# A change to a kernel

A Trainium2 kernel in raw Bass. Each change is traced through the code before it is run; then its result is given, and at the end why.

## The inputs

From the reference program:

~~~python
D_MODEL = 1024
BATCH = 1
SEQ = 256
DEPTH = 2
CHUNK = 64
Q_BLOCK = 128
RMS_EPS = 1e-6
FOX_HEADS = 4
FOX_HEAD_DIM = 64
DSA_HEADS = 4
DSA_HEAD_DIM = 64
DSA_KV_RANK = 128
IDX_HEADS = 8
IDX_HEAD_DIM = 32
IDX_TOPK = 256
RWKV_HEADS = 8
RWKV_HEAD_DIM = 64
RWKV_W_LORA = 64
RWKV_A_LORA = 64
RWKV_V_LORA = 32
RWKV_G_LORA = 128
RWKV_LN_EPS = 64e-5
FOX_W = FOX_HEADS * FOX_HEAD_DIM
DSA_W = DSA_HEADS * DSA_HEAD_DIM
RWKV_W = RWKV_HEADS * RWKV_HEAD_DIM
N_BRANCH = 3
GATE_W = N_BRANCH * D_MODEL
D_FF_DENSE = 2816
N_EXPERTS = 8
TOP_K_EXPERTS = 2
D_FF_EXPERT = 3584
FOX_COLS = (FOX_W, FOX_W, FOX_W, FOX_HEADS)
DSA_COLS = (DSA_W, DSA_KV_RANK, IDX_HEADS * IDX_HEAD_DIM, IDX_HEAD_DIM, IDX_HEADS)
RWKV_COLS = (RWKV_W, RWKV_W, RWKV_W, RWKV_W_LORA, RWKV_A_LORA, RWKV_G_LORA)
FOX_IN = sum(FOX_COLS)
DSA_IN = sum(DSA_COLS)
RWKV_IN = sum(RWKV_COLS)
D_IN = FOX_IN + DSA_IN + RWKV_IN + GATE_W
kernel_name = "hybrid_fox_dsa_rwkv7_moe_trunk"
~~~

The reference program's inputs, by name, type and shape:

~~~text
x: float32 [1, 256, 1024]
w_in: float32 [2, 1024, 6316]
b_gate: float32 [2, 3072]
g_mix: float32 [2, 1024]
fox_f_bias: float32 [2, 4]
dsa_kv_norm: float32 [2, 128]
dsa_w_uk: float32 [2, 4, 64, 128]
dsa_w_uv: float32 [2, 4, 128, 64]
rwkv_mu: float32 [2, 1792]
rwkv_w0: float32 [2, 512]
rwkv_w_up: float32 [2, 64, 512]
rwkv_a0: float32 [2, 512]
rwkv_a_up: float32 [2, 64, 512]
rwkv_g_up: float32 [2, 128, 512]
rwkv_k_k: float32 [2, 512]
rwkv_k_a: float32 [2, 512]
rwkv_r_k: float32 [2, 8, 64]
rwkv_ln_g: float32 [2, 512]
rwkv_ln_b: float32 [2, 512]
vres_down: float32 [1, 1024, 32]
vres_mu: float32 [1, 32]
vres_up: float32 [1, 32, 512]
vres_v0: float32 [1, 512]
p_fox: float32 [2, 256, 1024]
p_dsa: float32 [2, 256, 1024]
p_rwkv: float32 [2, 512, 1024]
w_out: float32 [2, 1024, 1024]
g_ffn: float32 [2, 1024]
ffn_w_gate: float32 [1, 1024, 2816]
ffn_w_up: float32 [1, 1024, 2816]
ffn_w_down: float32 [1, 2816, 1024]
router_w: float32 [1, 1024, 8]
router_b: float32 [1, 8]
moe_w_gate: float32 [1, 8, 1024, 3584]
moe_w_up: float32 [1, 8, 1024, 3584]
moe_w_down: float32 [1, 8, 3584, 1024]
g_final: float32 [1024]
~~~

## The kernel

This version passes the check below. Parts that the changes do not touch are left out, as marked.

~~~python
from contextlib import ExitStack
import concourse.bass as bass
from concourse import mybir
F32 = mybir.dt.float32
I32 = mybir.dt.int32
ALU = mybir.AluOpType
ACT = mybir.ActivationFunctionType
AX = mybir.AxisListType.X
PE_ENGINE = mybir.EngineType.PE
P = 128
D = 1024
KD = D // P
# ... lines 13 to 31 left out
NE = 8
FFE = 3584
NIT = 10
NPOS = 2 * NIT
LN_EPS = 64e-5
DECAY = 0.6065306597126334
# ... lines 38 to 42 left out
GROUPS = (NG, SCAP // 32)
NSLOT = sum(GROUPS)
NMAIN = NE // 2
HALVES = ((0, 512), (2048, 384))
NLOAD = 24
# ... lines 48 to 50 left out
FIN = (2, 5, 7, 0, 1, 4, 3, 6)
NSMALL = 17
def trunk(nc, a, out):
    ctx = ExitStack()
    with ctx:
# ... lines 56 to 93 left out
        tab = place("tab", [1, NPOS + 2], dt=I32)
# ... lines 95 to 98 left out
        cst = place("cst", [P, 8])
        junk = place("junk", [P, 1])
        tokr = place("tokr", [P, NT])
        fsq = place("fsq", [P, NT, 4])
        frs = place("frs", [P, NT])
# ... lines 104 to 125 left out
        grow = place("grow", [P, D], h0)
# ... lines 127 to 129 left out
        NS, NSE = 3, 8
# ... lines 131 to 206 left out
        xt = place("xt", [P, NT, D], r1)
# ... lines 208 to 210 left out
        ht = place("ht", [P, NT, D], mask0)
        xg = place("xg", [P, NG, KD, 32], lora0 + 4 * 2 * NG * 512)
        Ys = place("Ys", [P, NG, 256], norm0)
        assert mask0 + 4 * NT * D <= mask1 and norm0 + 4 * NG * 256 <= lora0
        E = overlay(moe0 + 4 * KD * 384 + 2048, end, [("SpT", [P, NG, T]), ("Sl", [P, NT, CAP]), ("Sp", [P, NT, NG, 4, 32]),
                                ("lg", [P, NT, NE]), ("mr", [P, NT, NE]), ("sl", [P, NT, NE]),
                                ("eqr", [P, NT, NE]), ("nr", [P, 4]),
                                ("gt", [P, NT, NE]), ("ex", [P, NT, NE]), ("pos", [P, NT, NE]),
                                ("tot", [P, NE]), ("ekey", [P, NE]), ("rank", [P, NE]),
                                ("small", [P, NE]), ("place2", [P, NE]), ("over", [P, NE]), ("extra", [P, NE]),
                                ("cb", [P, NE]), ("first", [P, NE]), ("capx", [P, NE]), ("count", [1, 2]),
                                ("eid", [P, NPOS]), ("base", [P, NPOS]),
                                ("posI", [P, NT, NPOS]), ("gateI", [P, NT, NPOS])])
        (SpT, Sl, Sp, lg, mr, sl, eqr, nr, gt, ex, pos) = (E[n] for n in (
            "SpT", "Sl", "Sp", "lg", "mr", "sl", "eqr", "nr", "gt", "ex", "pos"))
        H = overlay(h0 + 4 * KD * 384, ring0, [("beats", [P, NE, NE]), ("oh", [P, NPOS, NE]), ("ohx", [P, NPOS, NE]),
                                      ("ohf", [P, NPOS, NE]), ("pr", [P, NT, NPOS, NE])])
        beats, oh, ohx, ohf, pr = (H[n] for n in ("beats", "oh", "ohx", "ohf", "pr"))
        (tot, ekey, rank, small, place2, over, extra, cb, first, capx, count) = (E[n] for n in (
            "tot", "ekey", "rank", "small", "place2", "over", "extra", "cb", "first", "capx", "count"))
# ... lines 231 to 233 left out
        aT = [place(f"aT{g}", [P, 16, 32], at) for g, at in enumerate(
            (h0 + 4 * KD * 384, h0 + 4 * KD * 384 + 2048, moe0 + 4 * KD * 384))]
        banks = [ctx.enter_context(nc.psum_tensor(f"bank{i}", [P, 512], F32)) for i in range(8)]
        def sem(name):
            return ctx.enter_context(nc.semaphore(name))
        S = {n: sem(n) for n in (
            "consts", "rows_in", "gmix_in", "gmix", "tok_std", "tok_inv", "diag", "x_in", "smallw_in", "vecs", "sq_ready", "std_ready", "h_ready",
            "x_ready", "squares", "added", "fox_z", "fox_e", "fox_l", "fox_F", "max_ready", "exp_ready", "p_ready",
            "css", "cstd", "cn_ready", "sel_ready", "shift_ready", "k_ready", "tanh_ready", "masks", "amasks", "w_zero",
            "cum_ready", "ksq", "kinv", "kk_ready", "rk_ready", "exps_ready", "ar_ready", "ginv",
            "v_ready", "lo_ready", "t_first", "ti_ready", "t_copied", "x_copied", "gn_ready", "gsq", "gstd", "o_ready", "merged",
# ... lines 245 to 251 stand in the diff
        spare_full = [sem(f"spare_full{i}") for i in range(2)]
        bank_full = [sem(f"bank_full{i}") for i in range(8)]
        bank_done = [sem(f"bank_done{i}") for i in range(8)]
        def need(eng, name, value):
            assert value > 0
            eng.wait_ge(S[name], value)
        def stepper(eng, name):
            n = [0]
            def step(ins):
                ins.then_inc(S[name], 1)
                n[0] += 1
            def sync():
                if n[0]:
                    eng.wait_ge(S[name], n[0])
# ... lines 266 to 270 left out
        def open_bank(pe, name, b=None):
# ... lines 272 to 278 left out
            return banks[b]
        def close_bank(ins, name):
            ins.then_inc(bank_full[filling[name][0]], 1)
        def take(eng, name):
            b, n = filling[name]
            eng.wait_ge(bank_full[b], n)
            return banks[b]
# ... lines 286 to 291 left out
        loads = [0] * NSE
# ... lines 293 to 304 left out
        def ring_at(n):
            return (n + NS) % NSE
        def early(i, n):
            if n in SPARE[i]:
                k = SPARE[i][n]
                return spare[k], spare_full[k], 16 * (sum(list(SPARE[m].values()).count(k) for m in range(i))
                                                      + sum(SPARE[i].get(m) == k for m in range(n + 1)))
            q = RUN.index(NLOAD * i + n)
            si = ring_at(q)
            return slots[si], slot_full[si], 16 * (loads[si] + q // NSE + 1)
        def later_at(n):
            return ring_at(len(RUN) + n)
        early_loads = [sum(ring_at(q) == si for q in range(len(RUN))) for si in range(NSE)]
        w_in = a["w_in"]
        def c3(t, k, n):
            return t[:, 0:k * n].rearrange("p (k n) -> p k n", k=k)
# ... lines 321 to 324 left out
        def quarters(w, m):
            kind, c = MATS[m]
            if kind == "down":
                x_ = min(2, (FF - 512 * c) // 256)
                t = c3(w, 2 * x_, D)
                return [t[:, x_ * j:x_ * j + x_, 512 * i:512 * i + 512] for i, j in ((0, 0), (0, 1), (1, 0), (1, 1))]
            mh = min(256, (FF - 512 * c) // 2)
            t = c3(w, KD, 2 * mh)
            return [t[:, 4 * j:4 * j + 4, mh * i:mh * i + mh] for i, j in ((0, 0), (0, 1), (1, 0), (1, 1))]
        def mixes(m):
            kind, c = MATS[m]
            n = 512 if kind == "down" else min(256, (FF - 512 * c) // 2)
# ... lines 337 to 340 left out
        MATS = [(w, c) for c in range(NCH) for w in ("gate", "up")]
# ... lines 342 to 348 left out
        def _(pe):
# ... lines 350 to 367 left out
            def norm(n):
                if n:
                    b = open_bank(pe, f"st{n}")
                    for i, (kh, tt) in enumerate(QUADS):
                        pe.wait_ge(S["squares"], 4 * n + i + 1)
                        for k in range(4 * kh, 4 * kh + 4):
                            ins = mm(b[:, tt:tt + 1], nsq2[:, k, tt * P:(tt + 1) * P], ones[:, 0:1],
                                     start=i == 0 and k == 4 * kh, stop=i == 3 and k == 4 * kh + 3,
                                     skip_group_check=True)
                    close_bank(ins, f"st{n}")
            def token_sums(b, src, ks, first, last):
                for k in ks:
                    for tt in range(NT):
                        ins = mm(b[:, tt:tt + 1], src[:, k, tt * P:(tt + 1) * P], ones[:, 0:1],
                                 start=first and k == ks[0] and tt == 0, stop=last and k == ks[-1],
                                 skip_group_check=True)
# ... lines 384 to 388 left out
            def first_pair(name, w, n):
                b = v2(open_bank(pe, name))
                ks = (4, 5, 6, 7, 0, 1, 2, 3) if n else range(KD)
                for i, k in enumerate(ks):
                    if i in (0, 4):
                        pe.wait_ge(S["xr_ready"], (11 + i // 4) if n else 2 + i // 2)
# ... lines 395 to 421 left out
            for l in range(DEPTH):
# ... lines 423 to 627 left out
                for tt in range(NT):
                    b = v4(open_bank(pe, f"{l}vt{tt}"))
                    for j in range(4):
                        src = (mx[:, 8 + j] if l else vf[:, j])[:, tt * P:(tt + 1) * P]
# ... lines 632 to 716 left out
                def filler():
                    nm, src, off, g, j = fill.pop(0)
# ... lines 719 to 749 left out
                for c in range(NC):
# ... lines 751 to 770 left out
                    if c < NC - 1:
# ... lines 772 to 778 left out
                        for j in range(4):
                            for u in range(2):
                                ins = mm(bz[hs(u), j * HD:(j + 1) * HD], bt[hs(q), tt, head(u, j)],
                                         SA[hs(q), tt, col(u, j)], start=False, stop=j == 3,
                                         skip_group_check=True)
# ... lines 784 to 898 left out
                if l == 0:
# ... lines 900 to 928 left out
                    def plain(n, between=None):
# ... lines 930 to 932 left out
                        if n == 0:
                            pe.wait_ge(S["xr_ready"], 6)
                        block_of(o[:, 0], a11, lambda k: t[:, k, 0:P])
                        if n == 0:
                            between()
                            pe.wait_ge(S["xr_ready"], 8)
                        close_bank(block_of(o[:, 1], a12, lambda k: t[:, 4 + k, 0:P]), f"dm{n}b0")
                    def mixed_first(n):
# ... lines 941 to 943 left out
                        pe.wait_ge(S["mix_ready"], 4 * n + 4)
                        pe.wait_ge(S["h_ready"], KD + 4)
                        block_of(o3[:, 1], s4, lambda k: h[:, 4 + k, P:T])
                        pe.wait_ge(S["hd_ready"], 2)
# ... lines 948 to 950 left out
                        pe.wait_ge(S["hd_ready"], 3)
                        close_bank(block_of(bank7(n, 1)[:, 0], s2, lambda k: hd[:, 0, k, :]), f"dm{n}b1")
                        pe.wait_ge(S["hd_ready"], 4)
                        close_bank(block_of(o3[:, 0], a22, lambda k: hd[:, 2, k, :]), f"dm{n}b3")
                    def mixed(n):
# ... lines 956 to 959 left out
                        pe.wait_ge(S["mix_ready"], 4 * n + 3)
# ... lines 961 to 965 left out
                        pe.wait_ge(S["mix_ready"], 4 * n + 4)
# ... lines 967 to 979 left out
                    for n in range(NGU, len(MATS)):
# ... lines 981 to 984 left out
                        final = n == len(MATS) - 1
                        pe.wait_ge(S["hid_mix"], 4 * (c + 1))
                        def product(i, w, rhs):
# ... lines 988 to 993 left out
                            for r in range(4):
                                for k in range(x_):
                                    ins = mm(v4(banks[i])[:, r, :], w[:, k, r * P:r * P + P], rhs[:, k, :],
                                             start=new and r == 0 and k == 0, stop=final and r == 3 and k == x_ - 1,
                                             skip_group_check=True)
# ... lines 999 to 1005 left out
                        pe.wait_ge(S["mix_ready"], 4 * n + 3)
# ... lines 1007 to 1012 left out
                        pe.wait_ge(S["mix_ready"], 4 * n + 4)
                        ins = product(6, s4, hall[:, hi, P:T])
                        if not final:
                            ins.then_inc(S["dense_used"], 1)
# ... lines 1017 to 1023 left out
            def hold_clock(n):
                for i in range(n):
                    mm(banks[filling["1xo3"][0]][:, 0:T], ident[:, :], x[:, i, :], start=True, stop=True)
# ... lines 1027 to 1030 left out
            mm(b[:, 0:2 * NE].rearrange("p (t e) -> p t e", t=NT), upto[:, :], sl[:, :, :],
               start=True, stop=False, skip_group_check=True)
            mm(b[:, NE:3 * NE].rearrange("p (t e) -> p t e", t=NT), ones[:, :],
               sl[:, 0:1, :].broadcast_to([P, NT, NE]), start=False, stop=False, skip_group_check=True)
            close_bank(mm(b[:, 2 * NE:3 * NE], ones[:, :], sl[:, 1, :], start=False, stop=True,
                          skip_group_check=True), "cn")
# ... lines 1037 to 1048 left out
            def gather(ng):
                for g in range(ng):
                    for tt in range(NT):
                        for p in range(4):
                            ins = mm(banks[g][32 * p:32 * p + 32, 0:256].rearrange("s (b c) -> s b c", c=32),
# ... lines 1054 to 1056 left out
            def scatter(ng):
                for j in range(2):
                    for g in range(ng):
                        for p in range(4):
                            ins = mm(v2(banks[SCAT[p]])[:, j, :], Ys[32 * p:32 * p + 32, g, j * P:(j + 1) * P],
                                     SpT[32 * p:32 * p + 32, g, :], start=g == 0, stop=g == ng - 1)
                            if j == 1 and g == ng - 1:
                                ins.then_inc(S["s_full"], 1)
            def token_rows(n):
                tt, p = n // 4, n % 4
                for k in range(2 * p, 2 * p + 2):
                    mm(banks[FIN[n]][:, (k % 2) * P:(k % 2) * P + P], x[:, k, tt * P:(tt + 1) * P], ident[:, :],
                       start=k % 2 == 0, stop=False, skip_group_check=True)
            def item(s, i, j, last=False, hint=False, first=False):
                ng, ahead, marked = GROUPS[s], GROUPS[1 - s], None
                half_at = (2 * NG * s, 2 * NG * s + ng)
                def slot(n):
                    if first:
                        room, full, count = early(2 * i + s, n)
                        pe.wait_ge(full, count)
                        return room
                    si, r = later_at(n), n // NSE
                    pe.wait_ge(slot_full[si], i * 96 + 16 * (loads[si] + early_loads[si] + 3 * s - 6 + r + 1))
                    return slots[si]
# ... lines 1081 to 1091 left out
                def project(full, n0, width, b0, free, between=None):
                    for q in range(4):
# ... lines 1094 to 1097 left out
                        w = c3(slot(n0 + q), 2, 4 * width)
                        for g in range(ng):
                            if q == 0 and free is not None:
                                free(g)
                            for kk in range(2):
                                k = 2 * q + kk
                                for p in range(4):
                                    o = banks[b0 + g][32 * p:32 * p + 32, 0:width]
                                    ins = mm(o.rearrange("s (q x) -> s q x", q=4), xg[:, g, k, :],
                                             rows_of(w[:, kk, :], p), start=k == 0, stop=k == KD - 1)
# ... lines 1108 to 1113 stand in the diff
                    for g in range(ng):
                        if q == 0:
                            pe.wait_ge(S["aT_done"], i * 10 + (half_at[half] + g + 1))
                            if half == 0 and g == 2 and j is not None:
                                added(4)
                        o = banks[7][:, 0:256] if g == 2 else banks[6][:, 256 * g:256 * g + 256]
                        for b in range(nb_):
                            for p in range(4):
                                ins = mm(o[32 * p:32 * p + 32, :], aT[g][:, nb_ * q + b, :],
                                         w[:, b, 256 * p:256 * p + 256],
                                         start=half == 0 and q == 0 and b == 0 and g != 1,
                                         stop=half == 1 and q == 3 and b == nb_ - 1, skip_group_check=True)
                        if half == 1 and q == 3 and g == 1 and ng > 2:
                            ins.then_inc(S["d_full"], 1)
                    ins.then_inc(S["slots_used"], 1)
                def selection_t(ng):
                    for g in range(ng):
                        o = banks[4][:, 0:256] if g == 2 else banks[3][:, 256 * g:256 * g + 256]
# ... lines 1132 to 1143 left out
                project("up_full", 4, 512, 3, None if j is None else up_bank)
                project("gate_full", 8, 384, 0, gate_bank_again)
                if last:
                    added(4)
                for q in range(4):
                    down(0, 12, q)
                    if last and q < 3:
# ... lines 1151 to 1157 stand in the diff
                    if last and q == 1:
                        token_rows(4)
                        token_rows(5)
                    if last and q == 2:
                        pe.wait_ge(S["spt_done"], i * 3 + 3)
                        token_rows(6)
                    if hint and q == 2:
                        marked = pe.mark_branch_hint_location()
                if not last:
# ... lines 1167 to 1174 left out
            pe.wait_ge(S["tab_ready"], 2)
            rounds = pe.value_load(tab[0:1, NPOS:NPOS + 1], min_val=1, max_val=NIT - 1)
# ... lines 1177 to 1179 left out
            with nc.body("item_loop", valid_engines=[PE_ENGINE]):
                j = nc.snap(item_reg, min_val=1, max_val=NIT - 1)
# ... lines 1182 to 1186 left out
            item(1, rounds, rounds, last=True)
            pe.wait_ge(S["ys_act"], rounds * 2 + 2)
            last = GROUPS[-1]
            for tt in range(NT):
                if tt:
                    token_rows(7)
                for g in range(last):
                    for p in range(4):
                        ins = mm(banks[FIN[4 * tt + p]][:, 0:256],
                                 SpT[32 * p:32 * p + 32, g, tt * P:(tt + 1) * P], Ys[32 * p:32 * p + 32, g, :],
                                 start=False, stop=g == last - 1, skip_group_check=True)
                        if g == last - 1:
                            ins.then_inc(S["fin_full"], 1)
        @block.sync
        def _(sp):
            def vec(tile, row, ap):
                n = ap.shape[0]
                sp.dma_start(rows[row:row + n, tile, :], ap).then_inc(S["rows_in"], 16)
            def lk(ap):
                return ap.rearrange("l (k p) -> (l k) p", p=P)
            sp.dma_start(xt[:, :, :], a["x"][0].rearrange("(t p) d -> p t d", p=P)).then_inc(S["x_in"], 16)
            sp.dma_start(rows[0:16, 0, :], lk(a["g_mix"])).then_inc(S["gmix_in"], 16)
            def load(name, width, views):
                s, n = load_at[name]
                if (s, n - 1) in before:
                    sm, v = before[(s, n - 1)]
                    sp.wait_ge(sm, v)
                for i, (dst, src) in enumerate(views(slots[s])):
                    assert i == 0
                    sp.dma_start(dst, src).then_inc(slot_full[s], 16)
            before = {load_at[n]: released[n] for n in released}
            def columns(l, c0, n):
                src = w_in[l].rearrange("(k p) n -> p k n", p=P)[:, :, c0:c0 + n]
                return lambda t: [(c3(t, KD, n), src)]
# ... lines 1221 to 1239 left out
            for l in range(DEPTH):
                L = f"{l}"
                load(L + "w0", 512, columns(l, FOX0, 512))
                if l == 0:
# ... lines 1244 to 1256 left out
                    sp.dma_start(b_rt[:, :], a["router_b"].broadcast_to([P, NE])).then_inc(S["rows_in"], 16)
                s, n = load_at[L + "w1"]
                if (s, n - 1) in before:
                    sm, v = before[(s, n - 1)]
                    sp.wait_ge(sm, v)
                w = c3(slots[s], KD, 300)
                wv = w_in[l].rearrange("(k p) n -> p k n", p=P)
                sp.dma_start(w[:, :, 0:260], wv[:, :, FOX0 + 512:FOX0 + 772]).then_inc(slot_full[s], 16)
                sp.dma_start(w[:, :, 260:300], wv[:, :, DSA0 + 640:DSA0 + 680]).then_inc(S["w_tok"], 16)
                load(L + "w2", 384, columns(l, DSA0, 384))
                if l == 0:
                    need(sp, "fb_zero", 1)
                    need(sp, "w_zero", 2)
                    for dst, src in small:
                        sp.dma_start(dst, src, allow_slow_non_contiguous=True).then_inc(S["smallw_in"], 16)
# ... lines 1272 to 1280 left out
                sp.wait_ge(sm, v)
                w = c3(slots[s], 4, D)
                sp.dma_start(w[:, 0:2, :], a["p_fox"][l].rearrange("(k p) n -> p k n", p=P)).then_inc(S["pa_half"], 16)
                sp.dma_start(w[:, 2:4, :], a["p_dsa"][l].rearrange("(k p) n -> p k n", p=P)).then_inc(slot_full[s], 16)
                def paced(name, part, k, src, after):
                    s, n = load_at[name]
                    sm, v = before[(s, n - 1)]
                    sp.wait_ge(sm, v)
                    w = c3(slots[s], k, SLOT // k)
                    k0 = k // 4
                    for i in range(4):
                        if after[i]:
                            take(sp, after[i])
                        ins = sp.dma_start(w[:, k0 * i:k0 * i + k0, :], src[:, k0 * i:k0 * i + k0, :])
# ... lines 1295 to 1298 left out
                paced(L + "g5", "g5_part", KD, w_in[l].rearrange("(k p) n -> p k n", p=P)[:, :, GATE0 + 2560:GATE0 + 3072],
                      (None, f"{l}z3", f"{l}x4", f"{l}z4"))
                paced(L + "pb", "pb_part", 4, a["p_rwkv"][l].rearrange("(k p) n -> p k n", p=P),
                      (f"{l}SA0", f"{l}Z0", f"{l}Z1", f"{l}Z2"))
                for s in range(2):
                    src = a["w_out"][l].rearrange("(k p) n -> p k n", p=P)[:, :, 512 * s:512 * s + 512]
                    load(f"{l}wo{s}", 512, lambda t: [(c3(t, KD, 512), src)])
                if l == 0:
                    ld, st0 = loop_fill["d"]
                    srcs = {w: a[f"ffn_w_{w}"][0].rearrange("(k p) n -> p k n", p=P) for w in ("gate", "up", "down")}
                    for n, (kind, c) in enumerate(MATS):
                        t, sm, v = loop_fill["w"][n]
                        cols = min(512, FF - 512 * c)
                        if n >= 4:
                            sp.wait_ge(*dense_free[n - 4])
                        elif n:
                            si = (st0 + n - 1) % NS
                            sp.wait_ge(*before[(si, ld[si])])
                        else:
                            sp.wait_ge(S["merged"], 4)
                        if kind == "down":
                            dst, src = c3(t, cols // P, D), srcs[kind][:, 4 * c:4 * c + cols // P, :]
                        else:
                            dst, src = c3(t, KD, cols), srcs[kind][:, :, 512 * c:512 * c + cols]
                        sp.dma_start(dst, src).then_inc(sm, 16)
# ... lines 1324 to 1326 left out
                            before[(si, loop_fill["w"][n][2] // 16)] = dense_free[n]
            mg = a["moe_w_gate"][0].rearrange("e (k p) n -> e p k n", p=P)
            mu = a["moe_w_up"][0].rearrange("e (k p) n -> e p k n", p=P)
            md = a["moe_w_down"][0]
            def first_place(n):
                return early(0, n)[0:2]
            def second_place(n):
# ... lines 1334 to 1340 stand in the diff
                    nb_ = width // P
                    for q in range(4):
                        room, full = where(n)
                        if t_ is md:
                            r0 = c0 + nb_ * P * q
                            src = t_[bass.ds(e, 1), r0:r0 + nb_ * P, :].rearrange("o (p j) n -> o p j n", j=nb_)
                            dst = c3(room, nb_, D)
                        else:
# ... lines 1349 to 1355 stand in the diff
                m = NLOAD * i + n
                if n in SPARE[i]:
                    before = [NLOAD * o + q for o in range(2) for q in SPARE[o]
                              if SPARE[o][q] == SPARE[i][n] and NLOAD * o + q < m]
                else:
                    before = [RUN[RUN.index(m) - NSE]]
                if before:
                    sp.wait_ge(S["slots_used"], before[-1] + 1)
            def first_free(n):
                if n == NSE - NS:
                    for g in range(4):
                        need_sb(sp, f"1xo{g}")
                if n == NSE:
                    need_sb(sp, "rt")
                    for i in range(4):
                        need_sb(sp, f"ht{i // 2}{i % 2}")
                if n >= NSE:
# ... lines 1373 to 1379 stand in the diff
            expert(second, second_free, second_place)
            sp.dma_start(grow[:, :], a["g_final"].rearrange("(o d) -> o d", o=1).broadcast_to([P, D])
                         ).then_inc(S["g_row"], 16)
            with sp.Fori(1, rest) as i:
                e = sp.value_load(tab[0:1, bass.ds(i + 1, 1)], min_val=0, max_val=NE - 1)
# ... lines 1385 to 1392 stand in the diff
        def _(gp):
            count, sync = stepper(gp, "pool_step")
            def step(ins):
                count(ins)
                sync()
            sel = nc.gpsimd.affine_select
            nc.gpsimd.memset(fbias[:, :], 0.0).then_inc(S["fb_zero"], 1)
# ... lines 1400 to 1405 left out
            step(nc.gpsimd.memset(cst[:, 0:1], 0.0))
            step(nc.gpsimd.memset(cst[:, 1:2], EPS))
            step(nc.gpsimd.memset(cst[:, 2:3], 1e-12))
            step(nc.gpsimd.memset(cst[:, 3:4], LN_EPS))
            step(nc.gpsimd.memset(cst[:, 4:5], 1.0))
            nc.gpsimd.memset(cst[:, 5:6], 0.0).then_inc(S["consts"], 1)
            def masks():
# ... lines 1413 to 1449 left out
                step(nc.gpsimd.memset(jb[:, 0:2 * NMAIN], 1.0))
                step(nc.gpsimd.memset(jb[:, 2 * NMAIN:], 1001.0))
                for k in range(NIT - NMAIN):
                    j = 2 * (NMAIN + k)
# ... lines 1454 to 1456 left out
                for e in range(1, NE):
                    step(nc.gpsimd.memset(keyb[:, e:e + 1], float(-e)))
                nc.gpsimd.memset(cst[:, 5:6], 0.0).then_inc(S["masks"], 1)
# ... lines 1460 to 1467 left out
            nc.gpsimd.memset(cst[:, 5:6], 0.0).then_inc(S["amasks"], 1)
            for l in range(DEPTH):
                if l == 0:
                    nc.gpsimd.memset(ftok[:, :, :], 0.0).then_inc(S["f_w"], 1)
# ... lines 1472 to 1509 left out
        def _(act):
# ... lines 1511 to 1518 left out
            def norm_sq(n, dst, x_part):
                for g in range(4):
                    x_part(g)
                    A(dst[:, 2 * g:2 * g + 2, :], x[:, 2 * g:2 * g + 2, :], ACT.Square,
                      scale=1 / 32).then_inc(S["squares"], 1)
                step(A(junk[:, :], cst[:, 4:5], ACT.Sqrt))
            def dense_sq():
                for i, (kh, tt) in enumerate(QUADS):
                    need_sb(act, ("da4", "da1", "da5", "da6")[i])
                    q = (slice(0, P), slice(4 * kh, 4 * kh + 4), slice(tt * P, tt * P + P))
                    A(nsq2[q], x[q], ACT.Square, scale=1 / 32).then_inc(S["squares"], 1)
                step(A(junk[:, :], cst[:, 4:5], ACT.Sqrt))
            def norm_tok():
# ... lines 1532 to 1537 left out
                A(tokr[:, :], tokr[:, :], ACT.Sqrt, bias=cst[:, 1:2]).then_inc(S["tok_std"], 1)
                for i, (tt, g) in enumerate(XPARTS):
                    act.wait_ge(S["xr_ready"], i + 1)
# ... lines 1541 to 1544 left out
            def exps(n, l):
                for part, buf in enumerate((L0, L1b)):
                    need(act, "max_ready", 2 * n + part + 1)
                    for hh in range(4):
                        A(buf[:, hh, :], buf[:, hh, :], ACT.Exp, bias=st[:, 2 * (n % 2) + part, 1, hh:hh + 1],
                          scale=0.125, accum_out=st[:, 2 * (n % 2) + part, 2, hh:hh + 1]
                          ).then_inc(S["exp_ready"], 1)
            for l in range(DEPTH):
# ... lines 1553 to 1570 left out
                A(ccs[:, :], b[:, 0:T], ACT.Square, scale=KV ** -0.5).then_inc(S["css"], 1)
# ... lines 1572 to 1578 left out
                A(ft[:, :], ft[:, :], ACT.Exp, scale=-1.0).then_inc(S["fox_e"], 1)
                need(act, "fox_e", l + 1)
                A(ft[:, :], ft[:, :], ACT.Ln, bias=cst[:, 4:5]).then_inc(S["fox_l"], 1)
# ... lines 1582 to 1656 left out
                A(em[:, :, :].rearrange("p j (c t) -> p j c t", c=NC), cumc[:, :, :, 1:], ACT.Exp,
                  scale=DECAY).then_inc(S["exps_ready"], 1)
# ... lines 1659 to 1689 left out
                for g in range(2):
                    need_sb(act, f"{l}gm{g}")
                    A(ysq[:, 2 * g:2 * g + 2, :], ym[:, 2 * g:2 * g + 2, :], ACT.Square, scale=0.125).then_inc(S["gsq"], 1)
                b = take(act, L + "gv")
                done(A(ginv[:, :], b[:, 0:T], ACT.Sqrt, bias=cst[:, 3:4]), L + "gv")
# ... lines 1695 to 1701 left out
                if l == 0:
                    norm_std(2 * l + 1)
                    def first_product(n):
# ... lines 1705 to 1708 left out
                        A(p1[:, n % 2, 0:w], b[:, 0:w], ACT.Copy).then_inc(S["p1_done"], 1)
                    for c in range(NCH):
# ... lines 1711 to 1713 left out
                        A(cgu[0][:, 0:w], cgu[0][:, 0:w], ACT.Silu).then_inc(S["sig_done"], 1)
# ... lines 1715 to 1719 left out
                    done(A(fin7[:, 0, :], b[:, :], ACT.Copy), "da0")
            b = take(act, "rt")
            A(rst[:, :], b[:, 2 * NE:2 * NE + NT], ACT.Sqrt, bias=cst[:, 1:2]).then_inc(S["std_tok"], 1)
            need(act, "rs_tok", 1)
            for tt in range(NT):
                for g in range(2):
                    evac(f"ht{tt}{g}", ht[:, tt, 512 * g:512 * g + 512], scale=rst[:, tt:tt + 1])
# ... lines 1727 to 1730 left out
            def selection(s, i):
                act.wait_ge(S["spt_full"], i * 3 + (2 * s + 1))
                A(SpT[:, 0:2, :], v2(banks[3]), ACT.Copy).then_inc(S["spt_done"], 1)
                if s == 0:
                    act.wait_ge(S["spt_full"], i * 3 + 2)
                    A(SpT[:, 2, :], banks[4][:, 0:256], ACT.Copy).then_inc(S["spt_done"], 1)
            def item(s, i, j=None, last=False):
                ng = GROUPS[s]
                if j is not None:
                    selection(1 - s, j)
                def silu(half):
                    width = HALVES[half][1]
                    for g in range(ng):
                        if g < ng - 1:
                            act.wait_ge(S["gate_full"], i * 6 + (4 * s + (ng - 1) * half + g + 1))
                        else:
                            act.wait_ge(S["slots_used"], i * (2 * NLOAD) + (NLOAD * s + (4, 12)[half]))
                        if half:
                            act.wait_ge(S["av_done"], i * 10 + (NG + 2 * NG * s + g + 1))
                        elif s:
                            act.wait_ge(S["av_done"], i * 10 + (2 * NG + g + 1))
                        else:
                            act.wait_ge(S["av_done"], i * 10 + min(g + 2, NG))
                        A(gs[:, g, 0:width], banks[g][:, 0:width], ACT.Silu).then_inc(S["gs_done"], 1)
                silu(0)
# ... lines 1756 to 1761 stand in the diff
                    act.wait_ge(S["d_full"], i + 1)
                A(Ys[:, 0:2, :], v2(banks[6]), ACT.Copy).then_inc(S["ys_act"], 1)
            item(0, 0)
            act.wait_ge(S["tab_ready"], 2)
            rounds = act.value_load(tab[0:1, NPOS:NPOS + 1], min_val=1, max_val=NIT - 1)
            with act.Fori(0, rounds) as j:
# ... lines 1768 to 1774 stand in the diff
                    A(sq[:, 4 * tt + p, :], banks[FIN[4 * tt + p]][:, 0:256], ACT.Square, scale=1 / 32,
# ... lines 1776 to 1781 stand in the diff
            tt_ = V.tensor_tensor
            step, sync = stepper(dve, "vector_step")
            def col(t, c):
                return t[:, c:c + 1]
            need(dve, "consts", 1)
            def factor(n):
# ... lines 1788 to 1791 left out
                V.reciprocal(tokr[:, :], tokr[:, :]).then_inc(S["tok_inv"], 1)
# ... lines 1793 to 1796 left out
            def raw_part(o, i, g0, m):
                n = i.shape[2]
                tt_(o, i, VA[:, g0:g0 + m].unsqueeze(2).broadcast_to([P, m, n]), ALU.mult).then_inc(S["xr_ready"], 1)
# ... lines 1800 to 1805 left out
            dve.wait_ge(S["xr_ready"], 4)
# ... lines 1807 to 1828 left out
            def scores(l, nm, n, mask):
# ... lines 1830 to 1841 left out
                for part, (buf, nk) in enumerate(((L0, P), (L1b, T))):
                    s_ = st[:, 2 * (n % 2) + part]
                    need(dve, "exp_ready", 8 * n + 4 * part + 4)
                    step(V.reciprocal(s_[:, 3, :], s_[:, 2, :]))
# ... lines 1846 to 1848 left out
            for l in range(DEPTH):
# ... lines 1850 to 1897 left out
                for r in range(TOPK // 8):
                    for qt in range(NT):
                        src = (sc if r == 0 else wk)[:, qt, 0:nks[qt]]
                        step(V.max(m8[:, qt, :], src))
                    sync()
                    if r < TOPK // 8 - 1:
                        for qt in range(NT):
                            src = (sc if r == 0 else wk)[:, qt, 0:nks[qt]]
# ... lines 1906 to 1933 left out
                def shift(t0, t1, last=None, out=None):
# ... lines 1935 to 1937 left out
                    for t in range(t0, t1):
# ... lines 1939 to 1941 left out
                        if last and t == t1 - 1:
                            ins.then_inc(S[last], 1)
# ... lines 1944 to 1956 left out
                else:
                    V.memset(cst[:, 7:8], 0.0).then_inc(S["shift_ready"], 1)
# ... lines 1959 to 1982 left out
                V.memset(cst[:, 7:8], 0.0).then_inc(S["cum_ready"], 1)
                need_sb(dve, L + "ks")
                V.reciprocal(kinv[:, :], kinv[:, :]).then_inc(S["kinv"], 1)
# ... lines 1986 to 2114 left out
                V.reciprocal(ginv[:, :], ginv[:, :]).then_inc(S["ginv"], 1)
# ... lines 2116 to 2144 left out
                if l == 0:
                    def mix(n, part):
# ... lines 2147 to 2149 left out
                        if part == 0:
# ... lines 2151 to 2153 left out
                            tt_(s1, a21, a22, ALU.add).then_inc(S["mix_ready"], 1)
                            tt_(s3, a11, a21, ALU.subtract).then_inc(S["mix_ready"], 1)
                        else:
                            dve.wait_ge(S["mix_ready"], 4 * n + 1)
                            tt_(s2, s1, a11, ALU.subtract).then_inc(S["mix_ready"], 1)
                            dve.wait_ge(S["mix_ready"], 4 * n + 3)
                            tt_(s4, a12, s2, ALU.subtract).then_inc(S["mix_ready"], 1)
# ... lines 2161 to 2181 left out
                V.memset(cst[:, 6:7], 0.0).then_inc(S["x_ready"], 1)
                if l == 0:
# ... lines 2184 to 2192 left out
                    def combine(n):
# ... lines 2194 to 2207 left out
                        else:
                            dve.wait_ge(S["p1_done"], n - 1)
# ... lines 2210 to 2219 left out
                    for n in range(NGU):
# ... lines 2221 to 2224 left out
                        if n % 2:
                            x_ = 2 if c < NCH - 1 else 1
                            dve.wait_ge(S["sig_done"], c + 1)
# ... lines 2228 to 2267 left out
                    dve.wait_ge(S["xr_ready"], 12)
            need(dve, "std_tok", 1)
            V.reciprocal(rst[:, :], rst[:, :]).then_inc(S["rs_tok"], 1)
            need(dve, "rs_tok", 1)
            b = take(dve, "rt")
            for t in range(NT):
                ins = V.scalar_tensor_tensor(out=lg[:, t, :], in0=b[:, t * NE:(t + 1) * NE], scalar=rst[:, t:t + 1],
# ... lines 2275 to 2291 left out
            def pick(where, ng, c0=0):
                for t in range(NT):
                    ins = V.tensor_scalar(Sl[:, t, 0:32 * ng], iota[:, c0:c0 + 32 * ng], where(t), None, ALU.is_equal)
                return ins
            V.memset(cst[:, 6:7], 0.0).then_inc(S["av_done"], 3)
            b = take(dve, "cn")
            pv = b[:, 0:2 * NE].rearrange("p (t e) -> p t e", t=2)
            step(tt_(pos[:, :, :], pv, sl[:, :, :], ALU.mult))
            done(V.tensor_copy(tot[:, :], b[:, 2 * NE:3 * NE]), "cn")
# ... lines 2301 to 2307 left out
            def turn_slots(g):
                V.transpose(xg[:, g, :, :].rearrange("p k c -> p (k c)"), banks[g][:, 0:256]).then_inc(S["xg_done"], 1)
# ... lines 2310 to 2315 left out
            step(tt_(beats[:, :, :], ekey[:, :].unsqueeze(1).broadcast_to([P, NE, NE]),
                     ekey[:, :].unsqueeze(2).broadcast_to([P, NE, NE]), ALU.is_gt))
# ... lines 2318 to 2321 left out
            step(V.tensor_scalar(small[:, :], rank[:, :], NMAIN - 0.5, None, ALU.is_gt))
            step(V.tensor_scalar(place2[:, :], rank[:, :], 2.0, None, ALU.mult))
            sync()
            step(V.scalar_tensor_tensor(out=place2[:, :], in0=small[:, :], scalar=1.0 - 2 * NMAIN, in1=place2[:, :],
# ... lines 2326 to 2335 left out
            step(V.tensor_tensor_scan(cb[:, :], extra[:, :], extra[:, :], 0.0, ALU.add, ALU.max))
            sync()
            need(dve, "route_e", 2)
            step(tt_(gt[:, :, :], sl[:, :, :], ex[:, :, :], ALU.mult))
            sync()
            step(V.tensor_reduce(out=nr[:, 2:4], in_=gt[:, :, :], op=ALU.add, axis=AX))
            sync()
            step(V.reciprocal(nr[:, 2:4], nr[:, 2:4]))
# ... lines 2344 to 2350 stand in the diff
            def by_expert(t):
                return t.unsqueeze(2).broadcast_to([P, NPOS, NE])
            step(tt_(oh[:, :, :], by_expert(iota[:, 0:NPOS]), by_place(place2[:, :]), ALU.is_equal))
            step(tt_(ohx[:, :, :], by_expert(kj[:, :]), by_place(cb[:, :]), ALU.is_lt))
            sync()
            V.tensor_copy(tab[0:1, NPOS:NPOS + 2], count[:, :]).then_inc(S["tab_ready"], 1)
            step(tt_(ohf[:, :, :], by_expert(kj[:, :]), by_place(first[:, :]), ALU.is_lt))
# ... lines 2358 to 2365 left out
            step(tt_(ohf[:, :, :], oh[:, :, :], by_place(iota[:, 0:NE]), ALU.mult))
# ... lines 2367 to 2371 left out
            V.tensor_copy(tab[0:1, 0:NPOS], eid[0:1, :]).then_inc(S["tab_ready"], 1)
            for src, dst in ((pos, posI), (gt, gateI)):
                step(tt_(pr[:, :, :, :], oh[:, :, :].unsqueeze(1).broadcast_to([P, NT, NPOS, NE]),
                         src[:, :, :].unsqueeze(2).broadcast_to([P, NT, NPOS, NE]), ALU.mult))
                sync()
                step(V.tensor_reduce(out=dst[:, :, :], in_=pr[:, :, :, :], op=ALU.add, axis=AX))
                sync()
            step(tt_(posI[:, :, :], posI[:, :, :], base[:, :].unsqueeze(1).broadcast_to([P, NT, NPOS]), ALU.subtract))
            sync()
            def item(s, i, j, last=False):
                ng, ahead = GROUPS[s], GROUPS[1 - s]
                half_at = (2 * NG * s, 2 * NG * s + ng)
                slots4 = iota[:, 0:32 * ng].rearrange("p (g c) -> p g c", c=32).unsqueeze(2).broadcast_to([P, ng, 4, 32])
                def at(t, tt, n):
                    c = i * 2 + (s + n)
                    return t[:, tt, c:c + 1] if j is None else t[:, tt, bass.ds(c, 1)]
                def act_up(half):
                    width = HALVES[half][1]
                    for g in range(ng):
                        if g < ng - 1:
                            dve.wait_ge(S["up_full"], i * 6 + (4 * s + (ng - 1) * half + g + 1))
                        else:
                            dve.wait_ge(S["slots_used"], i * (2 * NLOAD) + (NLOAD * s + (8, 20)[half]))
                        dve.wait_ge(S["gs_done"], i * 10 + (half_at[half] + g + 1))
                        tt_(by_row(av[:, g, 0:width]), by_slot(gs[:, g, 0:width]), by_slot(banks[3 + g][:, 0:width]),
                            ALU.mult).then_inc(S["av_done"], 1)
                        dve.wait_ge(S["av_done"], i * 10 + (NG + half_at[half] + g + 1))
                        V.transpose(aT[g][:, 0:width // 32, :].rearrange("p b c -> p (b c)"),
                                    av[:, g, 0:width]).then_inc(S["aT_done"], 1)
                if j is not None:
                    for p in range(4):
                        dve.wait_ge(S["s_full"], i * 8 + (p + 1) if s else j * 8 + (p + 5))
                        o = x[:, 2 * p:2 * p + 2, :]
                        tt_(o, o, v2(banks[SCAT[p]]), ALU.add).then_inc(S["x_done"], 1)
                if not last:
# ... lines 2407 to 2409 left out
                for t in range(NT):
                    ins = V.tensor_scalar(Sp[:, t, 0:ng, :, :], slots4, at(posI, t, 0), at(gateI, t, 0),
# ... lines 2412 to 2415 left out
                if ng > 2:
                    dve.wait_ge(S["slots_used"], i * (2 * NLOAD) + NLOAD)
                    V.tensor_copy(Ys[:, 2, :], banks[7][:, 0:256]).then_inc(S["ys_dve"], 1)
                if not last:
                    for g in range(ahead):
                        dve.wait_ge(S["xg_full"], i * 5 + (NG + 2 * s + g + 1))
                        turn_slots(g)
            item(0, 0, None)
            dve.wait_ge(S["tab_ready"], 2)
            rounds = dve.value_load(tab[0:1, NPOS:NPOS + 1], min_val=1, max_val=NIT - 1)
            with dve.Fori(0, rounds) as j:
                item(1, j, j)
                item(0, j + 1, j)
# ... lines 2429 to 2443 stand in the diff
        "p_rwkv", "w_out", "g_ffn", "ffn_w_gate", "ffn_w_up", "ffn_w_down", "router_w", "router_b",
        "moe_w_gate", "moe_w_up", "moe_w_down", "g_final"]
def kernel(**inputs):
    import numpy as _np
    import concourse.bacc as _bacc
    from concourse import mybir as _mybir
    from concourse.bass_utils import run_bass_kernel_spmd as _run
# ... lines 2451 to 2456 left out
    o = nc.dram_tensor("out_0", (1, T, D), F32, kind="ExternalOutput").ap()
# ... lines 2458 to 2460 left out
~~~

## The check

Each version is built for the chip and then run in the instruction-level simulator with its race detector on. The run must end, and the outputs must be finite and agree with the reference within bounds. A version can fail by a data race, a semaphore race, a deadlock, NaN or inf, wrong values, a read of memory that it has not written, or a refusal by the build. The simulator fills memory that was never written with NaN and refuses most reads of bytes that still belong to an earlier tile.

## Change 1, to the kernel above

~~~diff
--- before.py
+++ after.py
@@ -245,7 +245,7 @@
             "rel_used", "hid_ready", "gates_in", "hT_done", "route", "route_e", "route_x",
             "route_g", "route_n", "xw_ready", "std_tok", "rs_tok", "route_c", "sel_item",
             "out_tok", "stored", "vector_step", "scalar_step", "pool_step",
-            "tab_ready", "g_row", "fin_full", "fin_sq", "fin_sum", "xslot_full", "xr_ready", "dense_used", "mix_ready", "hd_ready", "hid_mix", "p1_done", "sig_done", "fin_ready", "x_final", "pa_half", "f_w", "g5_part", "pb_part", "w_tok", "fb_zero",
+            "tab_ready", "g_row", "end_full", "grown", "fin_inv", "out_act", "fin_full", "fin_sq", "fin_sum", "xslot_full", "xr_ready", "dense_used", "mix_ready", "hd_ready", "hid_mix", "p1_done", "sig_done", "fin_ready", "x_final", "pa_half", "f_w", "g5_part", "pb_part", "w_tok", "fb_zero",
             "slots_used", "gate_full", "gs_done", "up_full", "av_done", "t_full", "aT_done", "d_full",
             "ys_act", "ys_dve", "xg_full", "xg_done", "spt_full", "spt_done", "s_full", "x_done")}
         slot_full = [sem(f"slot_full{i}") for i in range(NSE)]
@@ -1108,6 +1108,18 @@
                             if q == 3 and g < ng - 1:
                                 ins.then_inc(S[full], 1)
                         ins.then_inc(S["slots_used"], 1)
+                def down_end(n0):
+                    nb_ = HALVES[1][1] // P
+                    w = c3(slot(n0 + 3), nb_, D)
+                    for b in range(nb_):
+                        if b == nb_ - 1:
+                            need(pe, "end_full", 16)
+                        for g in range(ng):
+                            for p in range(4):
+                                ins = mm(banks[6][32 * p:32 * p + 32, 256 * g:256 * g + 256], aT[g][:, nb_ * 3 + b, :],
+                                         w[:, b, 256 * p:256 * p + 256], start=False, stop=b == nb_ - 1,
+                                         skip_group_check=True)
+                    ins.then_inc(S["slots_used"], 1)
                 def down(half, n0, q):
                     nb_ = HALVES[half][1] // P
                     w = c3(slot(n0 + q), nb_, D)
@@ -1151,7 +1163,10 @@
                         token_rows(q)
                 project("up_full", 16, 384, 3, None)
                 for q in range(4):
-                    down(1, 20, q)
+                    if last and q == 3:
+                        down_end(20)
+                    else:
+                        down(1, 20, q)
                     if last and q == 0:
                         selection_t(ng)
                         token_rows(3)
@@ -1334,7 +1349,7 @@
                 return early(1, n)[0:2]
             def later_place(n):
                 return slots[later_at(n)], slot_full[later_at(n)]
-            def expert(e, free, where):
+            def expert(e, free, where, last=False):
                 n = 0
                 for t_, half in ((mg, 0), (mu, 0), (mg, 1), (md, 0), (mu, 1), (md, 1)):
                     c0, width = HALVES[half]
@@ -1349,7 +1364,12 @@
                             src = t_[bass.ds(e, 1), :, 2 * q:2 * q + 2, c0:c0 + 4 * width]
                             dst = c3(room, 2, 4 * width)
                         free(n)
-                        sp.dma_start(dst, src.rearrange("o p k n -> (o p) k n")).then_inc(full, 16)
+                        src = src.rearrange("o p k n -> (o p) k n")
+                        if last and n == NLOAD - 1:
+                            sp.dma_start(dst[:, 0:nb_ - 1, :], src[:, 0:nb_ - 1, :]).then_inc(full, 16)
+                            sp.dma_start(dst[:, nb_ - 1:nb_, :], src[:, nb_ - 1:nb_, :]).then_inc(S["end_full"], 16)
+                        else:
+                            sp.dma_start(dst, src).then_inc(full, 16)
                         n += 1
             sp.wait_ge(S["merged"], 8)
             def held(n, i):
@@ -1373,7 +1393,7 @@
                     held(n, 0)
             expert(0, first_free, first_place)
             sp.wait_ge(S["tab_ready"], 2)
-            rest = sp.value_load(tab[0:1, NPOS + 1:NPOS + 2], min_val=1, max_val=NPOS - 1)
+            rest = sp.value_load(tab[0:1, NPOS + 1:NPOS + 2], min_val=1, max_val=NPOS - 2)
             second = sp.value_load(tab[0:1, 1:2], min_val=0, max_val=NE - 1)
             def second_free(n):
                 held(n, 1)
@@ -1385,8 +1405,13 @@
                 def free(n):
                     sp.wait_ge(S["slots_used"], i * NLOAD + (NLOAD + n - NSE + 1))
                 expert(e, free, later_place)
+            final = sp.value_load(tab[0:1, bass.ds(rest + 1, 1)], min_val=0, max_val=NE - 1)
+            def free_final(n):
+                sp.wait_ge(S["slots_used"], rest * NLOAD + (NLOAD + n - NSE + 1))
+            expert(final, free_final, later_place, last=True)
             for tt in range(NT):
-                sp.wait_ge(S["out_tok"], 4 * tt + 4)
+                sp.wait_ge(S["out_tok"], tt + 1)
+                sp.wait_ge(S["out_act"], tt + 1)
                 sp.dma_start(out[0, tt * P:(tt + 1) * P, :], xt[:, tt, :]).then_inc(S["stored"], 16)
             sp.wait_ge(S["stored"], 16 * NT)
         @block.gpsimd
@@ -1756,6 +1781,7 @@
                 silu(1)
                 if last:
                     selection(s, i)
+                    A(junk[:, :], cst[:, 4:5], ACT.Sqrt)
                 if s:
                     act.wait_ge(S["slots_used"], i * (2 * NLOAD) + 2 * NLOAD)
                 else:
@@ -1768,7 +1794,6 @@
                 item(1, j, j)
                 item(0, j + 1, j)
             item(1, rounds, rounds, last=True)
-            A(junk[:, :], cst[:, 4:5], ACT.Sqrt)
             for tt in range(NT):
                 for p in range(4):
                     need(act, "fin_full", 4 * tt + p + 1)
@@ -1776,6 +1801,9 @@
                       accum_out=fsq[:, tt, p:p + 1]).then_inc(S["fin_sq"], 1)
                 need(act, "fin_sum", tt + 1)
                 A(frs[:, tt:tt + 1], frs[:, tt:tt + 1], ACT.Sqrt, bias=cst[:, 1:2]).then_inc(S["fin_ready"], 1)
+                need(act, "fin_inv", tt + 1)
+                need(act, "grown", 4 * tt + 4)
+                A(xt[:, tt, 512:D], xt[:, tt, 512:D], ACT.Copy, scale=frs[:, tt:tt + 1]).then_inc(S["out_act"], 1)
         @block.vector
         def _(dve):
             V = nc.vector
@@ -2344,7 +2372,7 @@
             sync()
             step(tt_(gt[:, :, :], gt[:, :, :], nr[:, 2:4].unsqueeze(2).broadcast_to([P, NT, NE]), ALU.mult))
             step(V.tensor_scalar(count[:, 0:1], cb[0:1, NE - 1:NE], NMAIN - 1.0, None, ALU.add))
-            step(V.tensor_scalar(count[:, 1:2], cb[0:1, NE - 1:NE], 2.0, 2.0 * NMAIN - 1.0, ALU.mult, ALU.add))
+            step(V.tensor_scalar(count[:, 1:2], cb[0:1, NE - 1:NE], 2.0, 2.0 * NMAIN - 2.0, ALU.mult, ALU.add))
             step(tt_(first[:, :], cb[:, :], extra[:, :], ALU.subtract))
             def by_place(t):
                 return t.unsqueeze(1).broadcast_to([P, NPOS, NE])
@@ -2429,15 +2457,21 @@
             item(1, rounds, rounds, last=True)
             need(dve, "g_row", 16)
             for t in range(NT):
+                def grow_part(p):
+                    tt_(xt[:, t, 256 * p:256 * p + 256], banks[FIN[4 * t + p]][:, 0:256], grow[:, 256 * p:256 * p + 256],
+                        ALU.mult).then_inc(S["grown"], 1)
+                for p in range(3):
+                    need(dve, "fin_sq", 4 * t + p + 1)
+                    grow_part(p)
                 need(dve, "fin_sq", 4 * t + 4)
                 V.tensor_reduce(out=frs[:, t:t + 1], in_=fsq[:, t, :], op=ALU.add, axis=AX).then_inc(S["fin_sum"], 1)
+                grow_part(3)
                 need(dve, "fin_ready", t + 1)
-                step(V.reciprocal(frs[:, t:t + 1], frs[:, t:t + 1]))
-                sync()
-                for p in range(4):
-                    V.scalar_tensor_tensor(out=xt[:, t, 256 * p:256 * p + 256], in0=banks[FIN[4 * t + p]][:, 0:256],
-                                           scalar=frs[:, t:t + 1], in1=grow[:, 256 * p:256 * p + 256],
-                                           op0=ALU.mult, op1=ALU.mult).then_inc(S["out_tok"], 1)
+                V.reciprocal(frs[:, t:t + 1], frs[:, t:t + 1]).then_inc(S["fin_inv"], 1)
+                need(dve, "fin_inv", t + 1)
+                need(dve, "grown", 4 * t + 4)
+                V.tensor_scalar(xt[:, t, 0:512], xt[:, t, 0:512], frs[:, t:t + 1], None,
+                                ALU.mult).then_inc(S["out_tok"], 1)
 _INS = ["x", "w_in", "b_gate", "g_mix", "fox_f_bias", "dsa_kv_norm", "dsa_w_uk", "dsa_w_uv", "rwkv_mu",
         "rwkv_w0", "rwkv_w_up", "rwkv_a0", "rwkv_a_up", "rwkv_g_up", "rwkv_k_k", "rwkv_k_a", "rwkv_r_k",
         "rwkv_ln_g", "rwkv_ln_b", "vres_down", "vres_mu", "vres_up", "vres_v0", "p_fox", "p_dsa",
~~~

### Trace

1. The diff, hunk by hunk:
   - Semaphores `end_full`, `grown`, `fin_inv` and `out_act` are added.
   - PE gains `down_end(n0)`: bank 6, `aT[g]`, one slot, `end_full`, `slots_used`. It replaces `down(1, 20, 3)` in the last item.
   - SP's `expert` gains `last`, which splits load 23 into two DMAs.
   - The `rest` bound drops to `NPOS - 2`, and a `final` expert follows the loop.
   - The output DMA waits on `out_tok` and `out_act`.
   - ACT's junk Sqrt moves into `item`, and ACT gains a scaling of `xt[:, tt, 512:D]`.
   - DVE's `count[:, 1:2]` constant falls by one.
   - DVE's tail becomes `grow_part`, reduce, reciprocal and `tensor_scalar`.

2. Does every expert still load exactly once? With c = the last `cb`, `rounds` = 3 + c. Items number 1 + 2(3 + c) + 1 = 8 + 2c. `rest` was 7 + 2c and is now 6 + 2c. SP issues expert 0, tab[1], then loop i = 1..rest-1 reading tab[2..6+2c], then `final` at tab[rest+1] = tab[7+2c]. That is 8 + 2c experts. For c = 0 the loop runs 1..5, reads tab[2..6], and final reads tab[7]. For c = 6 (rounds 9), rest = 18 fits the new maximum and final reads tab[19], inside the NPOS = 20 ids. The counts agree.

3. Is the final expert's slot reuse still gated? The loop wait is `i * NLOAD + (NLOAD + n - NSE + 1)`, and expert index i+1 has load m = 24(i+1) + n. `free_final` uses the same formula with i = rest, giving m - 8 + 1 for its index rest+1. With c = 0 (rest 6) and n = 0 it waits for 144 + 17 = 161, which is load 160 used when m = 168. Load 23 waits for 184, which is load 183 used when m = 191. `expert` calls `free(n)` before either DMA half. Closed.

4. Does PE's wait on the split slot cover its bytes? For `md` half 1, width 384 gives nb_ = 3. The first DMA writes blocks 0 and 1 and adds 16 to `full`. The second writes block 2 and adds 16 to `end_full`. `slot(n0 + 3)` waits on the unchanged `slot_full` count, which load 23 still raises by 16. Blocks 0 and 1 are read after that. At b = 2 `need(pe, "end_full", 16)` precedes the first read of `w[:, 2, ...]`. The Trainium skill's DMA page warns that two in-flight DMAs sharing one semaphore can fill each other's count; here each half has its own. `end_full` is raised once in the kernel, so its wait has one meaning.

5. Does `down_end` lose waits or accumulation state? `down` at q = 3 has no `aT_done` wait; that sits under `q == 0` and covers all of `aT[g]`. Its blocks 3·3 + b are 9, 10 and 11 of the 12 that width 384 writes. The last item is s = 1, so ng = `GROUPS[1]` = 2 and bank 7 with the `d_full` branch does not apply. All matmuls have start=False, as q = 3, half 1 had before. The interleaving of g over disjoint 256-column halves clears no bits, because no start appears. The order of additions for each element is still b = 0, 1, 2.

6. Is bank 6 complete when ACT reads it? One `slots_used` increment follows b = 2, g = 1, p = 3, so the total stays 24 per item. ACT waits for `i * 48 + 48`. The skill's tensor engine page states that matmuls complete in program order, so this increment covers all of them.

7. Does the moved Sqrt disturb ACT? It runs after `silu(1)` and `selection`, so no Silu follows. The next work is a Copy into `Ys`, then Square. The activation page says copy is in every set, and the loads are placed by the build anyway. It touches `junk` and `cst[:, 4:5]`, as before. No deadlock arises: it waits on nothing.

8. Can DVE's tail meet ACT or PE in a PSUM bank? For t = 0, FIN gives banks 2, 5, 7, 0; for t = 1, banks 1, 4, 3, 6. ACT Square on FIN[4t+p] raises `fin_sq` to 4t+p+1. `grow_part(p)` waits for that value for p = 0..2, and 4t+4 precedes `grow_part(3)`. ACT has moved to another bank, and all eight are distinct, so PE's later matmuls hit others. `token_rows(7)` targets bank 6, after `ys_act`. No shared bank is found.

9. Are the `frs` and `xt` handoffs ordered?
   - For t = 0, DVE reduces on `fin_sq` 4, raising `fin_sum` 1.
   - ACT takes the Sqrt and raises `fin_ready` 1.
   - DVE takes the reciprocal after that wait and raises `fin_inv` 1.
   - DVE waits for its own `fin_inv` 1 and `grown` 4, then scales columns 0:512.
   - ACT waits for the same two, then scales 512:1024. The halves are disjoint.

   For t = 1 the values are 8, 2, 2, 2 and 8. The removed `step`/`sync` pair on the reciprocal is replaced by `fin_inv`, which covers the same-engine read that the vector page warns is stale without a semaphore.

10. Could the tail deadlock? ACT at t = 0 blocks on `fin_inv` 1 and `grown` 4. DVE reaches both needing only `fin_ready` 1, already issued. DVE then needs `fin_sq` 5, which ACT gives after its Copy, and that Copy needs nothing further. SP waits for `out_tok` tt+1 and `out_act` tt+1, one increment each per t, and then reads `xt[:, tt]`. The chain is acyclic.

11. Does the earlier write of `xt` overwrite a live tile? `xt[:, 0]` is now written from `fin_sq` 1 and `xt[:, 1]` from `fin_sq` 5, while PE may still read `SpT`, `Ys` and `x`. Before, `xt[:, 0]` was already written while PE's tt = 1 matmuls read `Ys` and `x` with nothing ordering them. For `xt[:, 1]`, the address `r1` and the neighbouring placements are left out, so an alias with `SpT` or `Ys` cannot be excluded; no printed line shows one.

12. Are the new operands legal? `grow_part` has one PSUM input and one SBUF input. `tensor_scalar` and the ACT Copy take a [P, 1] fp32 `frs` in SBUF and work in place on identical ranges. `grow` is covered by `need(dve, "g_row", 16)`. The product (value × g) × inv differs only in rounding.

13. Weighing: no printed line yields a fault. The riskiest new access is the read of block 2 of the last slot, closed by `need(pe, "end_full", 16)`. The remaining doubt is the unseen placement of `xt` from step 11. The forecast is a pass.

Verdict before the run: it passes the check (chance of passing: 85 in 100).

### Result

The version passed the check. It also gave the right result on a Trainium2 chip.

## Why change 1 passed

A near version failed with a data race:

~~~text
PsumBankConflict: PSUM bank conflict (core 0): Activation READ(bank2) and the earlier DVE READ(bank2) both use PSUM bank 2, partitions 0-31, and nothing orders them: the earlier instruction is DVE instruction #913 and engine Activation is only synchronized with DVE instructions through #912.
Prior Instruction I-13080 : DVE TensorTensor wait:S[fin_full]>=1 out=[dt.float32@xt_191_set:[[2048, 128], [1, 256]]] in=[dt.float32@bank2_set:[[512, 128], [1, 256]], dt.float32@grow_91_set:[[1024, 128], [1, 256]]] op=AluOpType.mult  update:S[grown]++1
[cut]
~~~

From that version to this one:

~~~diff
--- before.py
+++ after.py
@@ -2458,10 +2458,13 @@
             need(dve, "g_row", 16)
             for t in range(NT):
-                for p in range(4):
-                    need(dve, "fin_full", 4 * t + p + 1)
+                def grow_part(p):
                     tt_(xt[:, t, 256 * p:256 * p + 256], banks[FIN[4 * t + p]][:, 0:256], grow[:, 256 * p:256 * p + 256],
                         ALU.mult).then_inc(S["grown"], 1)
+                for p in range(3):
+                    need(dve, "fin_sq", 4 * t + p + 1)
+                    grow_part(p)
                 need(dve, "fin_sq", 4 * t + 4)
                 V.tensor_reduce(out=frs[:, t:t + 1], in_=fsq[:, t, :], op=ALU.add, axis=AX).then_inc(S["fin_sum"], 1)
+                grow_part(3)
                 need(dve, "fin_ready", t + 1)
                 V.reciprocal(frs[:, t:t + 1], frs[:, t:t + 1]).then_inc(S["fin_inv"], 1)
~~~

The place most likely to break is PSUM bank sharing between ACT and DVE in the tail. ACT's `Square` and DVE's `grow_part` both read `banks[FIN[4 * t + p]]`, and neither writes it. The skill's PSUM page states that two engines on one bank and quadrant collide, reads against reads included.

The near version shows this. There DVE waited with `need(dve, "fin_full", 4 * t + p + 1)`, which is also what ACT's `Square` waits for. Both engines were released by the same matmul. The message names DVE's TensorTensor on `bank2` with `wait:S[fin_full]>=1`, and an Activation READ of `bank2` that nothing orders against it. Bank 2 is `FIN[0]`, so this is the first part of t = 0.

The passing version waits for `need(dve, "fin_sq", 4 * t + p + 1)` for p = 0 to 2. `fin_sq` is incremented by the `Square` that reads that bank, so DVE starts after ACT has finished there. The last part, `grow_part(3)`, follows `need(dve, "fin_sq", 4 * t + 4)`. The eight entries of `FIN` are distinct, so ACT's next `Square` uses another bank.

The rule comes from the skill page, and the message confirms that the checker enforces it. The version also gave the right result on a chip.

The trace in hindsight. The forecast was right. Step 8 decided it: it pairs each `grow_part` with its `fin_sq` value and notes that the eight banks are distinct. The last step named block 2 of the split slot as the riskiest access; the near failure points to step 8's banks instead, though `end_full` does close block 2. The counts hold: 8 + 2c experts, the last at tab[7+2c], and, for c = 0, a final wait of 184. Step 11 rested on the left-out placement of `r1`; the simulator pass settles that doubt for the checker, and the chip run gave a right result.

To carry over. When an elementwise pass on one engine is moved earlier so that it reads a PSUM bank and quadrant another engine also reads, check that the two reads are ordered, for example by its wait on the other reader's completion; a wait of both on the matmul that filled the bank is not enough.
